# A change to a kernel

A Trainium2 kernel in Tile for eight cores. Each change is traced through the code before it is run; then its result is given, and at the end why.

## The inputs

From the reference program:

~~~python
D_MODEL = 1024
BATCH = 1
SEQ = 256
DEPTH = 2
CHUNK = 64
Q_BLOCK = 128
FOX_HEADS = 4
FOX_HEAD_DIM = 64
SB_HEADS = 4
SB_HEAD_DIM = 64
GDN_HEADS = 4
GDN_KEY_DIM = 128
GDN_VAL_DIM = 128
CONV_WIDTH = 4
FOX_W = FOX_HEADS * FOX_HEAD_DIM
SB_W = SB_HEADS * SB_HEAD_DIM
GDN_KW = GDN_HEADS * GDN_KEY_DIM
GDN_VW = GDN_HEADS * GDN_VAL_DIM
MIX_W = FOX_W + SB_W + GDN_VW
N_BRANCH = 3
FFN_HIDDEN = 2816
N_SUBLAYERS = 3
IN_SIZES = (FOX_W, FOX_W, FOX_W, FOX_HEADS,
            SB_W, SB_W, SB_W,
            2 * GDN_KW + GDN_VW, GDN_HEADS, GDN_HEADS,
            GDN_VW,
            N_BRANCH * D_MODEL)
IN_COLS = sum(IN_SIZES)
DEEPNORM_ALPHA = (2.0 * DEPTH) ** 0.25
DEEPNORM_BETA = (8.0 * DEPTH) ** -0.25
LN_EPS = 1e-5
RMS_EPS = 1e-6
kernel_name = 'hybrid_fox_sb_gdn_macaron_deepnorm'
_drawn_inputs = setup_float32
def setup_float32(seed: int = 0) -> dict:
    key = jax.random.key(0)
    ks = jax.random.split(key, 20)
    f32 = jnp.float32
    def nrm(k, shape, s):
        return jax.random.normal(k, shape, f32) * s
    x = nrm(ks[0], (BATCH, SEQ, D_MODEL), 1.0)
    c = nrm(ks[1], (BATCH, D_MODEL), 1.0)
    w_ada = nrm(ks[2], (DEPTH, D_MODEL, N_SUBLAYERS * 3 * D_MODEL), 0.2 * D_MODEL ** -0.5)
    b_ada = nrm(ks[3], (DEPTH, N_SUBLAYERS * 3 * D_MODEL), 0.02)
    ln_g = 1.0 + nrm(ks[4], (DEPTH, N_SUBLAYERS, D_MODEL), 0.02)
    ln_b = nrm(ks[5], (DEPTH, N_SUBLAYERS, D_MODEL), 0.02)
    ffn_w_up = nrm(ks[6], (DEPTH, 2, D_MODEL, 2 * FFN_HIDDEN), D_MODEL ** -0.5)
    ffn_w_down = nrm(ks[7], (DEPTH, 2, FFN_HIDDEN, D_MODEL), DEEPNORM_BETA * FFN_HIDDEN ** -0.5)
    w_in = nrm(ks[8], (DEPTH, D_MODEL, IN_COLS), D_MODEL ** -0.5)
    b_forget = jax.random.uniform(ks[9], (DEPTH, FOX_HEADS), f32, 1.0, 5.0)
    conv_w = nrm(ks[10], (DEPTH, CONV_WIDTH, 2 * GDN_KW + GDN_VW), CONV_WIDTH ** -0.5)
    gdn_a_log = jnp.log(jax.random.uniform(ks[11], (DEPTH, GDN_HEADS), f32, 1.0, 16.0))
    dt = jnp.exp(jax.random.uniform(ks[12], (DEPTH, GDN_HEADS), f32, math.log(1e-3), math.log(1e-1)))
    gdn_dt_bias = dt + jnp.log(-jnp.expm1(-dt))
    gdn_norm_g = 1.0 + nrm(ks[13], (DEPTH, GDN_VAL_DIM), 0.02)
    w_branch = jnp.concatenate([nrm(ks[14], (DEPTH, FOX_W, D_MODEL), FOX_W ** -0.5),
                                nrm(ks[15], (DEPTH, SB_W, D_MODEL), SB_W ** -0.5),
                                nrm(ks[16], (DEPTH, GDN_VW, D_MODEL), GDN_VW ** -0.5)], axis=1)
    w_o = nrm(ks[17], (DEPTH, D_MODEL, D_MODEL), DEEPNORM_BETA * D_MODEL ** -0.5)
    return {'x': x, 'c': c, 'w_ada': w_ada, 'b_ada': b_ada, 'ln_g': ln_g, 'ln_b': ln_b,
            'ffn_w_up': ffn_w_up, 'ffn_w_down': ffn_w_down, 'w_in': w_in, 'b_forget': b_forget,
            'conv_w': conv_w, 'gdn_a_log': gdn_a_log, 'gdn_dt_bias': gdn_dt_bias,
            'gdn_norm_g': gdn_norm_g, 'w_branch': w_branch, 'w_o': w_o}
def setup_float32(seed=0):
    import zlib
    import numpy as np
    out = dict(_drawn_inputs(seed))
    spreads = {}
    factors = {'b_ada': 3.203, 'gdn_norm_g': 8.0}
    for name, (base, spread) in spreads.items():
        noise = np.random.default_rng([zlib.crc32(name.encode()), seed]).standard_normal(out[name].shape)
        drawn = base * np.exp(spread * noise) if base else spread * noise
        out[name] = __import__('jax').numpy.asarray(drawn.astype(out[name].dtype))
    for name, factor in factors.items():
        out[name] = (out[name] * factor).astype(out[name].dtype)
    return out
def setup_inputs():
    return {k: jnp.asarray(v).astype(jnp.bfloat16) for k, v in setup_float32(0).items()}
~~~

## The kernel

This version passes the check below. Parts that the changes do not touch are left out, as marked.

~~~python
import numpy as np
import ml_dtypes
from concourse import mybir
import concourse.bass as bass
BF = mybir.dt.bfloat16
F32 = mybir.dt.float32
AF = mybir.ActivationFunctionType
OP = mybir.AluOpType
AX = mybir.AxisListType
GROUP = [list(range(8))]
ALL8 = ("core_a", "core_b", "hbm")
H4 = ("core_a", "core_b")
# ... lines 13 to 16 left out
HID = 352
GATE_COLS = 3596
# ... lines 19 to 28 left out
def _const_tables():
    i = np.arange(128)[:, None]
    j = np.arange(128)[None, :]
    ident = np.eye(128)
# ... lines 33 to 40 left out
    cb = np.concatenate(cols, axis=1).astype(ml_dtypes.bfloat16)
# ... lines 42 to 44 left out
    am = np.concatenate([fox, sbm], axis=2).astype(ml_dtypes.bfloat16)
# ... lines 46 to 54 left out
def kernel(tc, ins, outs):
    nc = tc.nc
    PE, V, A, P, SP = nc.tensor, nc.vector, nc.scalar, nc.gpsimd, nc.sync
    out = outs[0]
    pid = nc.partition_id()
    head = pid // 2
    half = pid % 2
    cb_np, am_np, sel_np = _const_tables()
    cb_d = nc.inline_tensor(cb_np, name="cbtab")
# ... lines 64 to 70 stand in the diff
        cin = wt.tile([128, 8], BF, name="cin")
        vr = wt.tile([32, 128], BF, name="vr")
        br = wt.tile([72, 2, 128], BF, name="br")
        lnr = wt.tile([96, 128], BF, name="lnr")
        cb = wt.tile([128, 13 * 128], BF, name="cb")
        am = wt.tile([128, 512], BF, name="am")
        selc = wt.tile([128, 16], F32, name="selc")
# ... lines 78 to 122 stand in the diff
            c = wt.tile([128, 4, 128], BF, name=f"wcc{l}")
            o = wt.tile([128, 1024], BF, name=f"wo{l}")
# ... lines 125 to 173 stand in the diff
        lm1 = cb[:, 640:768]
        def lmt(n):
            return cb[:, 768 + 128 * n:896 + 128 * n]
        def two(ap):
            return ap.unsqueeze(1).broadcast_to([128, 2, 128])
        sc = wk.tile([128, 8], BF, name="sc")
        A.activation(out=sc[:], in_=cin[:], func=AF.Silu)
        def to_cols(src, n, name):
            pv = psum((128, 1024), BF)
            PE.transpose(pv[:, 0:n], src, ident[0:n, 0:n])
            t = wk.tile([128, n], F32, name=name)
            V.tensor_copy(t[:], pv[:, 0:n])
            return t
        def own(src, n, name):
            t = wk.tile([128, n], F32, name=name)
            V.tensor_copy(t[:].unsqueeze(2), src[:, 0:8 * n].rearrange("p (a b) -> p a b", b=8)[:, :, bass.ds(pid, 1)])
# ... lines 190 to 249 stand in the diff
            return sca[i + 1][:, 0:1] if i < 5 else ln_g(5)
        def all_gather(out_ap, in_ap, pattern):
            with tc.collective(replica_groups=GROUP, shared_outs=[out_ap], sems=1) as cc:
                (s,) = cc.sems
                inc = cc.remote_dma_broadcast_einops(out_ap, in_ap, remote_sem=s, repeat=pattern)
                cc.wait_inc(s, inc, acquire=[out_ap])
        def all_to_all(out_ap, in_ap):
            with tc.collective(replica_groups=GROUP, shared_outs=[out_ap], sems=1) as cc:
                (s,) = cc.sems
                inc = cc.remote_dma_broadcast_einops(out_ap, in_ap, remote_sem=s, rearrange="R p S f -> S p R f")
                cc.wait_inc(s, inc, acquire=[out_ap])
        def awb_rows(i, w, ncols, name):
            t = rot.tile([33, ncols], BF, name=name, tag="awb" + str(ncols), bufs=1)
            st = abst[i]
            for c0 in range(0, ncols, 512):
                n = min(512, ncols - c0)
                ps = psum()
                for k in range(8):
                    PE.matmul(ps[0:33, 0:n], lhsT=st[:, k, :], rhs=w[:, k, c0:c0 + n], start=(k == 0), stop=(k == 7))
                A.copy(out=t[:, c0:c0 + n], in_=ps[0:33, 0:n])
            return t
        pm0 = psum()
        for j in range(2):
            for k in range(8):
                PE.matmul(pm0[:, j:j + 1], lhsT=wada_a[:, k, j, :], rhs=sc[:, k:k + 1], start=(j == 0 and k == 0), stop=(j == 1 and k == 7))
        m0 = wk.tile([128, 2], F32, name="m0")
        V.tensor_tensor(out=m0[:], in0=pm0[:, 0:2], in1=bo[:], op=OP.add)
        V.tensor_scalar(out=m0[:, 1:2], in0=m0[:, 1:2], scalar1=1.0, scalar2=None, op0=OP.add)
        px = psum((128, 1024), BF)
        for t in range(2):
            PE.transpose(px[:, 128 * t:128 * t + 128], xs[:, t, :], ident)
        ax = rot.tile([128, 256], F32, name="ax", tag="ax")
        A.mul(out=ax[:], in_=px[:, 0:256], mul=ALPHA)
        zb = rot.tile([128, 256], BF, name="za", tag="za")
# ... lines 284 to 293 stand in the diff
            V.tensor_tensor(out=st[:, 8:10], in0=st[:, 0:2], in1=st[:, 0:2], op=OP.mult)
            V.tensor_tensor(out=st[:, 4:6], in0=st[:, 2:4], in1=st[:, 8:10], op=OP.subtract)
            V.tensor_scalar(out=st[:, 4:6], in0=st[:, 4:6], scalar1=LN_EPS, scalar2=None, op0=OP.max)
            A.activation(out=st[:, 10:12], in_=st[:, 4:6], func=AF.Ln)
            A.activation(out=st[:, 6:8], in_=st[:, 10:12], func=AF.Exp, scale=-0.5)
            if i < 6:
                dg = rot.tile([128, 2, 128], F32, name="dg", tag="dg", bufs=1)
                for t in range(2):
                    V.tensor_scalar(out=dg[:, t, :], in0=identf[:], scalar1=st[:, 6 + t:7 + t], scalar2=None, op0=OP.mult)
                pb = psum()
                PE.matmul(pb[:, 0:256], lhsT=onesf[:], rhs=dg[:].rearrange("p t n -> p (t n)"), start=True, stop=True)
                rb = rot.tile([128, 256], F32, name="rb", tag="rb")
# ... lines 306 to 312 left out
            ms = rot.tile([33, 256], BF, name="ms", tag="ms")
# ... lines 314 to 326 left out
        for q in range(2):
            t = wk.tile([128, 2, 33], BF, name=f"mst{q}")
            P.memset(t[:], 0.0)
            msts.append(t)
        identf = wk.tile([128, 128], F32, name="identf")
# ... lines 332 to 344 stand in the diff
                with tc.collective(replica_groups=GROUP, shared_outs=[rec[:]], sems=1) as cc:
                    inc = cc.remote_dma_broadcast_einops(rec[:], pay[:], remote_sem=cc.sems[0], rearrange="R p S f -> S p R f")
                    cc.wait_inc(cc.sems[0], inc, acquire=[rec[:]])
            else:
                dst = adar[ada_l]
                with tc.collective(replica_groups=GROUP, shared_outs=[rec[:], dst[:]], sems=2) as cc:
                    inc2 = cc.remote_dma_broadcast_einops(dst[:], adap[ada_l][:], remote_sem=cc.sems[1], repeat="R p f -> S p R f")
                    inc = cc.remote_dma_broadcast_einops(rec[:], pay[:], remote_sem=cc.sems[0], rearrange="R p S f -> S p R f")
                    cc.wait_inc(cc.sems[1], inc2, acquire=[dst[:]])
                    cc.wait_inc(cc.sems[0], inc, acquire=[rec[:]])
# ... lines 355 to 363 stand in the diff
            P.tensor_scalar(out=axa[:], in0=ax[:], scalar1=a_next(i), scalar2=None, op0=OP.mult)
            za = rot.tile([128, 256], BF, name="za", tag="za")
            V.scalar_tensor_tensor(out=za[:], in0=ys[:, 0:256], scalar=s2a[:], in1=axa[:], op0=OP.mult, op1=OP.add)
# ... lines 367 to 387 stand in the diff
            t = rot.tile([128, 256], F32, name="axt", tag="axt")
            P.tensor_tensor(out=t[:], in0=z[:], in1=rb[:], op=OP.mult)
            V.tensor_tensor(out=t[:], in0=t[:], in1=nb[:, 0:256], op=OP.add)
            gb = wk.tile([128, 2], F32, name=f"gb{i}")
            P.tensor_scalar(out=gb[:, 0:1], in0=ln_g(i), scalar1=ALPHA, scalar2=None, op0=OP.mult)
            P.tensor_scalar(out=gb[:, 1:2], in0=ln_b(i), scalar1=ALPHA, scalar2=None, op0=OP.mult)
            n = rot.tile([128, 256], F32, name="ax", tag="ax")
            P.tensor_scalar(out=n[:], in0=t[:], scalar1=gb[:, 0:1], scalar2=gb[:, 1:2], op0=OP.mult, op1=OP.add)
# ... lines 396 to 432 stand in the diff
                    PE.matmul(yp[j // 2][:, 256 * (j % 2):256 * (j % 2) + 256], lhsT=wd[0:sz, k, 128 * j:128 * j + 128],
                              rhs=hs[k][0:sz], start=(k == 0 and j % 2 == 0), stop=(k == 2 and j % 2 == 1))
            if norm is not None:
                return yp, st, rb
            return yp
        def mixer_consts(l):
            c = {}
            ea = wk.tile([128, 1], F32, name=f"ea{l}")
            A.activation(out=ea[:], in_=alog_raw[:, l:l + 1], func=AF.Exp)
            sl = wk.tile([128, 6], F32, name=f"sl{l}")
# ... lines 443 to 453 left out
            P.memset(gx[:, :, 0:3], 0.0)
            qz = wk.tile([128, 2, 128], BF, name=f"qz{l}")
            P.memset(qz[:], 0.0)
            vz = wk.tile([128, 2, 2, 128], BF, name=f"vz{l}")
            P.memset(vz[:], 0.0)
            return dict(S=S, dgc=dgc, bs=bs, rows=rows, gx=gx, qz=qz, vz=vz)
        def mixer(l, U, awb, aws, st, ms, rb, c):
            w, ws = win[l], wsc[l]
            S, rows, gx, qz, vz = c["S"], c["rows"], c["gx"], c["qz"], c["vz"]
            s_a, s_b, s_g, s_f, s_lb, s_ng = (S[0:97, v, :] for v in range(6))
            def wtile(shape, dt, name):
                return rot.tile(shape, dt, name=name, tag="m_" + name, bufs=1)
            def proj(col):
                ps = psum()
                for k in range(8):
                    PE.matmul(ps[:, 0:256], lhsT=w[:, k, col:col + 128], rhs=U[:, k, :], start=(k == 0), stop=False)
                PE.matmul(ps[:, 0:256], lhsT=awb[:, col:col + 128], rhs=ms[:], start=False, stop=True)
                return ps
# ... lines 472 to 478 stand in the diff
            V.tensor_scalar(out=y[:], in0=y[:], scalar1=c["bs"][0:65], scalar2=selc[0:65, 6:7], op0=OP.add, op1=OP.mult)
            sil = []
            for t, col in enumerate((0, 128, 256)):
                ps = proj(col)
                V.tensor_tensor(out=gx[:, t, 3:259], in0=ps[:, 0:256], in1=rb, op=OP.mult)
# ... lines 484 to 539 left out
            V.tensor_tensor(out=v2(X), in0=v2(tmp2), in1=two(ident), op=OP.add)
            V.tensor_tensor(out=v2(tmp), in0=v2(LT), in1=two(lmt(0)), op=OP.mult)
            V.tensor_tensor(out=v2(XT), in0=v2(tmp), in1=two(ident), op=OP.add)
            cts = []
            for n in range(1, 7):
                ct = wtile([128, 256], BF, f"ct{n}")
                (V if n == 1 else P).tensor_tensor(out=v2(ct), in0=v2(LT), in1=two(lmt(n)), op=OP.mult)
                cts.append(ct)
            pk2 = proj(384)
            kT = wtile([128, 256], BF, "kT")
            V.tensor_tensor(out=kT[:], in0=pk2[:, 0:256], in1=rb, op=OP.mult)
            pq2 = proj(512)
            hs = bass.ds(half * 128, 128)
            V.scalar_tensor_tensor(out=qz[0:64, 0, :], in0=pq2[0:64, hs], scalar=0.125, in1=rb[0:64, hs], op0=OP.mult, op1=OP.mult)
            V.scalar_tensor_tensor(out=qz[64:128, 1, :], in0=pq2[64:128, hs], scalar=0.125, in1=rb[64:128, hs], op0=OP.mult, op1=OP.mult)
            for t in range(2):
                pvt = psum()
                for k in range(8):
                    PE.matmul(pvt[:, 0:128], lhsT=U[:, k, 128 * t:128 * t + 128], rhs=w[:, k, 640:768], start=(k == 0), stop=False)
                PE.matmul(pvt[:, 0:128], lhsT=ms[:, 128 * t:128 * t + 128], rhs=awb[:, 640:768], start=False, stop=True)
                for a in range(2):
                    A.activation(out=vz[:, t, a, 64 * a:64 * a + 64], in_=pvt[:, 64 * a:64 * a + 64], func=AF.Copy, scale=st[:, 6 + t:7 + t])
            for n in range(6):
                pT = psum()
                for t in range(2):
                    s_ = slice(128 * t, 128 * t + 128)
                    PE.matmul(pT[:, s_], lhsT=cts[n][:, s_], rhs=X[:, s_], start=True, stop=True)
                T = rot.tile([128, 256], BF, name="T", tag="T")
                V.tensor_copy(T[:], pT[:, 0:256])
                pXT = psum()
                PE.matmul(pXT[:, 0:256], lhsT=ident, rhs=XT[:], start=True, stop=False)
# ... lines 571 to 677 left out
            c0, c1 = slice(0, 128), slice(128, 256)
# ... lines 679 to 686 left out
            pst = psum()
# ... lines 688 to 700 left out
            A.activation(out=osq[:], in_=po[:, hs], func=AF.Square)
            og = wtile([128, 128], F32, "og")
            V.tensor_tensor(out=og[:], in0=po[:, hs], in1=ge[:, hs], op=OP.mult)
            pms = psum()
            PE.matmul(pms[:, 0:128], lhsT=ones, rhs=osq[:], start=True, stop=True)
            rs = wtile([128, 128], F32, "rs")
            V.scalar_tensor_tensor(out=rs[:], in0=pms[:, 0:128], scalar=1.0 / 128, in1=eq[:], op0=OP.mult, op1=OP.add)
            A.activation(out=rs[:], in_=rs[:], func=AF.Ln)
# ... lines 709 to 715 stand in the diff
                py = psum()
                for hh in range(4):
                    PE.matmul(py[:, 0:256].rearrange("p (b n) -> p b n", b=2), lhsT=wb[:, hh, :], rhs=orec[:, 2 * hh:2 * hh + 2, a, :], start=(hh == 0), stop=(hh == 3))
                ys.append(py)
            ma = wtile([128, 256], F32, "ma")
            mb = wtile([128, 256], F32, "mb")
            V.scalar_tensor_tensor(out=ma[:], in0=gts[0][:], scalar=1.0, in1=ys[0][:, 0:256], op0=OP.add, op1=OP.mult)
            V.scalar_tensor_tensor(out=mb[:], in0=gts[1][:], scalar=1.0, in1=ys[1][:, 0:256], op0=OP.add, op1=OP.mult)
            P.tensor_tensor(out=ma[:], in0=ma[:], in1=mb[:], op=OP.add)
            mc = wtile([128, 256], F32, "mc")
            V.scalar_tensor_tensor(out=mc[:], in0=gts[2][:], scalar=1.0, in1=ys[2][:, 0:256], op0=OP.add, op1=OP.mult)
            mg = wtile([128, 256], BF, "mg")
            V.tensor_tensor(out=mg[:], in0=ma[:], in1=mc[:], op=OP.add)
            yp = [psum() for _ in range(4)]
            for j in range(8):
                PE.matmul(yp[j // 2][:, 256 * (j % 2):256 * (j % 2) + 256], lhsT=wo[l][:, 128 * j:128 * j + 128], rhs=mg[:], start=True, stop=True)
            return yp
        def rows_of(i):
            if i == 6:
# ... lines 735 to 746 stand in the diff
            awb, aws = aw
# ... lines 748 to 763 stand in the diff
            for hh in range(2):
                ps = psum()
                for r in range(4):
                    PE.matmul(ps[:, 128 * r:128 * r + 128], lhsT=U[:, 4 * hh + r, 128 * t:128 * t + 128], rhs=ident, start=(r == 0), stop=False)
                PE.matmul(ps[:], lhsT=ms[:, 128 * t:128 * t + 128], rhs=gbf[0:33, 512 * hh:512 * hh + 512], start=False, stop=True)
                if hh == 0:
                    A.activation(out=ot[:, t, 512 * hh:512 * hh + 512], in_=ps[:], func=AF.Copy, scale=st[:, 6 + t:7 + t])
# ... lines 771 to 773 left out
~~~

## The check

Each version is built for the chip and then run in the instruction-level simulator with its race detector on. The run must end, and the outputs must be finite and agree with the reference within bounds. A version can fail by a data race, a semaphore race, a deadlock, NaN or inf, wrong values, a read of memory that it has not written, or a refusal by the build. The simulator fills memory that was never written with NaN and refuses most reads of bytes that still belong to an earlier tile. Tile gives a tile its slot at its first write; tiles of one tag take their slots in the order in which the code first writes them, while other ready work may be reordered; a deadlock over slots is found when the kernel is built.

## Change 1, to the kernel above

~~~diff
--- before.py
+++ after.py
@@ -64,7 +64,8 @@
     am_d = nc.inline_tensor(am_np, name="amtab")
     sel_d = nc.inline_tensor(sel_np, name="seltab")
     with tc.sbuf_pool(name="wt", bufs=1) as wt, tc.sbuf_pool(name="wk", bufs=1) as wk, \
-         tc.sbuf_pool(name="rot", bufs=2) as rot, tc.psum_pool(name="ps", bufs=8) as psp:
+         tc.sbuf_pool(name="rot", bufs=2) as rot, tc.psum_pool(name="ps", bufs=8) as psp, \
+         tc.manual_schedule(engines={mybir.EngineType.Activation, mybir.EngineType.SP}):
         def psum(shape=(128, 512), dt=F32):
             return psp.tile(list(shape), dt, name="ps", tag="ps")
         xs = wt.tile([128, 2, 128], BF, name="xs")
@@ -78,45 +79,53 @@
         scr = wt.tile([128, 2, 12], BF, name="scr")
         V.memset(vr[:], 0.0)
         SP.dma_start(out=cin[:], in_=ins["c"][0].rearrange("(p k) -> p k", p=128))
-        wada_a = wt.tile([128, 8, 2, 128], BF, name="wada_a")
-        wada = [wt.tile([128, 8, 896 + 256 * l], BF, name=f"wada{l}", tag="wada", bufs=1) for l in range(1)]
+        wada_a = wt.tile([128, 8, 2, 128], BF, name="wada_a", tag="wada1", bufs=1)
+        wada = [wt.tile([128, 8, n], BF, name=f"wada{q}", tag=f"wada{q // 2}", bufs=1) for q, n in enumerate((384, 512, 1152))]
         wsrc = [ins["w_ada"][l].rearrange("(p k) n -> p k n", p=128) for l in range(2)]
         for j in range(2):
             SP.dma_start(out=wada_a[:, :, j, :], in_=wsrc[0][:, :, bass.ds(pid * 128 + 1024 * j, 128)])
         A.dma_start(out=cb[:, 0:128], in_=cb_d[:, 0:128])
         A.dma_start(out=xs[:], in_=ins["x"][0].rearrange("(t p) d -> p t d", p=128))
-        for l in range(2):
-            A.dma_start(out=br[:, l, :], in_=ins["b_ada"][l].rearrange("(j n) -> j n", n=128))
+        A.dma_start(out=br[:, 0, :], in_=ins["b_ada"][0].rearrange("(j n) -> j n", n=128))
         A.dma_start(out=selc[:], in_=sel_d[:, :])
-        A.dma_start(out=lnr[0:48, :], in_=ins["ln_g"].rearrange("l s (j n) -> (l s j) n", n=128))
-        A.dma_start(out=lnr[48:96, :], in_=ins["ln_b"].rearrange("l s (j n) -> (l s j) n", n=128))
         wup, wdn, win, wsc, wfa, wsb, wcc, wo = {}, {}, {}, {}, {}, {}, {}, {}
+        ev = [None]
+        def gate(inst):
+            ev[0] = inst
+        def ld(out, in_):
+            i = SP.dma_start(out=out, in_=in_)
+            if ev[0] is not None:
+                tc.add_manual_dep(i.ins, ev[0].ins.name, mybir.DependencyInfo(mybir.DependencyClass.Sync, mybir.DependencyReason.DATA), reason="load window")
+                ev[0] = None
         def load_up(l, f):
             t = wt.tile([128, 8, 2 * HID], BF, name="wup", tag="wup", bufs=2)
             src = ins["ffn_w_up"][l, f].rearrange("(k p) n -> p k n", p=128)
-            SP.dma_start(out=t[:, :, 0:HID], in_=src[:, :, bass.ds(pid * HID, HID)])
-            SP.dma_start(out=t[:, :, HID:], in_=src[:, :, bass.ds(pid * HID + 8 * HID, HID)])
+            ld(t[:, :, 0:HID], src[:, :, bass.ds(pid * HID, HID)])
+            ld(t[:, :, HID:], src[:, :, bass.ds(pid * HID + 8 * HID, HID)])
             wup[(l, f)] = t
         def load_down(l, f):
             t = wt.tile([128, 3, 1024], BF, name="wdn", tag="wdn", bufs=2)
             src = ins["ffn_w_down"][l, f]
-            SP.dma_start(out=t[:, 0:2, :], in_=src[0:256].rearrange("(k p) n -> p k n", p=128))
-            SP.dma_start(out=t[0:96, 2, :], in_=src[256:352])
+            ld(t[:, 0:2, :], src[0:256].rearrange("(k p) n -> p k n", p=128))
+            ld(t[0:96, 2, :], src[256:352])
             wdn[(l, f)] = t
-        def load_in(l):
-            t = wt.tile([128, 8, 1280], BF, name="win", tag="win", bufs=1)
-            s = wt.tile([128, 8, 65], BF, name="wsc", tag="wsc", bufs=2)
+        def load_in(l, part):
             src = ins["w_in"][l].rearrange("(k p) n -> p k n", p=128)
-            P.memset(s[:], 0.0)
-            for dst, col in ((0, 2052), (128, 1540), (256, 2564)):
-                SP.dma_start(out=t[:, :, dst:dst + 128], in_=src[:, :, bass.ds(head * 128 + col, 128)])
+            if part == 0:
+                t = wt.tile([128, 8, 1280], BF, name="win", tag="win", bufs=1)
+                s = wt.tile([128, 8, 65], BF, name="wsc", tag="wsc", bufs=2)
+                P.memset(s[:], 0.0)
+                win[l], wsc[l] = t, s
+            t = win[l]
+            if part < 2:
+                for dst, col in (((0, 2052), (128, 1540)), ((256, 2564),))[part]:
+                    ld(t[:, :, dst:dst + 128], src[:, :, bass.ds(head * 128 + col, 128)])
+                return
             for dst, col in ((384, 256), (448, 1028), (512, 0), (576, 772), (640, 512), (704, 1284)):
-                SP.dma_start(out=t[:, :, dst:dst + 64], in_=src[:, :, bass.ds(head * 64 + col, 64)])
-            SP.dma_start(out=t[:, :, 768:896], in_=src[:, :, bass.ds(head * 128 + 3084, 128)])
+                ld(t[:, :, dst:dst + 64], src[:, :, bass.ds(head * 64 + col, 64)])
+            ld(t[:, :, 768:896], src[:, :, bass.ds(head * 128 + 3084, 128)])
             for g in range(3):
-                SP.dma_start(out=t[:, :, 896 + 128 * g:1024 + 128 * g],
-                             in_=src[:, :, bass.ds(pid * 128 + GATE_COLS + 1024 * g, 128)])
-            win[l], wsc[l] = t, s
+                ld(t[:, :, 896 + 128 * g:1024 + 128 * g], src[:, :, bass.ds(pid * 128 + GATE_COLS + 1024 * g, 128)])
         def load_out(l):
             a = wt.tile([128, 4, 128], BF, name=f"wfa{l}")
             b = wt.tile([128, 4, 128], BF, name=f"wsb{l}")
@@ -125,49 +134,65 @@
             P.memset(a[64:128], 0.0)
             P.memset(b[0:64], 0.0)
             br = ins["w_branch"][l]
-            SP.dma_start(out=a[0:64], in_=br[0:256].rearrange("(h p) n -> p h n", p=64))
-            SP.dma_start(out=b[64:128], in_=br[256:512].rearrange("(h p) n -> p h n", p=64))
-            SP.dma_start(out=c[:], in_=br[512:1024].rearrange("(h p) n -> p h n", p=128))
-            SP.dma_start(out=o[:], in_=ins["w_o"][l])
+            ld(a[0:64], br[0:256].rearrange("(h p) n -> p h n", p=64))
+            ld(b[64:128], br[256:512].rearrange("(h p) n -> p h n", p=64))
+            ld(c[:], br[512:1024].rearrange("(h p) n -> p h n", p=128))
+            ld(o[:], ins["w_o"][l])
             wfa[l], wsb[l], wcc[l], wo[l] = a, b, c, o
         load_up(0, 0)
-        SP.dma_start(out=cb[:, 128:], in_=cb_d[:, 128:])
-        SP.dma_start(out=selc[:], in_=sel_d[:, :])
-        SP.dma_start(out=am[:], in_=am_d[bass.ds(half, 1)].rearrange("o p k -> (o p) k"))
         gbf = wt.tile([128, 1024], BF, name="gbf")
         bias_raw = wt.tile([128, 2], BF, name="bias_raw")
         alog_raw = wt.tile([128, 2], BF, name="alog_raw")
         P.memset(gbf[:], 0.0)
         P.memset(bias_raw[:], 0.0)
         P.memset(alog_raw[:], 0.0)
-        load_down(0, 0)
-        SP.dma_start(out=wada[0][:], in_=wsrc[0][:, :, bass.ds(pid * 896 + 2048, 896)])
-        for l in range(2):
-            wrow = ins["w_in"][l, bass.ds(pid * 128, 128)]
-            A.dma_start(out=scr[:, l, 0:4], in_=wrow[:, 768:772])
-            A.dma_start(out=scr[:, l, 4:12], in_=wrow[:, 3076:3084])
-        for l in range(2):
-            for t in range(3):
-                SP.dma_start(out=vr[12 * l + 4 * t:12 * l + 4 * t + 4, :],
-                             in_=ins["conv_w"][l][:, bass.ds(head * 128 + 512 * t, 128)])
-        SP.dma_start(out=vr[24:26, :], in_=ins["gdn_norm_g"][:, :])
-        SP.dma_start(out=bias_raw[0:1, :], in_=ins["b_forget"].rearrange("l o -> o l"))
-        SP.dma_start(out=bias_raw[64:65, :], in_=ins["gdn_dt_bias"].rearrange("l o -> o l"))
-        SP.dma_start(out=alog_raw[64:65, :], in_=ins["gdn_a_log"].rearrange("l o -> o l"))
-        load_in(0)
-        load_out(0)
-        load_up(0, 1)
-        wada.append(wt.tile([128, 8, 1152], BF, name="wada1", tag="wada", bufs=1))
-        SP.dma_start(out=wada[1][:], in_=wsrc[1][:, :, bass.ds(pid * 1152, 1152)])
-        load_down(0, 1)
-        load_up(1, 0)
-        load_down(1, 0)
-        load_in(1)
-        load_out(1)
-        load_up(1, 1)
-        load_down(1, 1)
-        SP.dma_start(out=gbf[0:1, :], in_=ins["ln_g"][1, 2:3, :])
-        SP.dma_start(out=gbf[32:33, :], in_=ins["ln_b"][1, 2:3, :])
+        def load_w0():
+            for l in range(2):
+                wrow = ins["w_in"][l, bass.ds(pid * 128, 128)]
+                ld(scr[:, l, 0:4], wrow[:, 768:772])
+                ld(scr[:, l, 4:12], wrow[:, 3076:3084])
+            load_down(0, 0)
+            ld(wada[0][:], wsrc[0][:, :, bass.ds(pid * 384 + 2048, 384)])
+            load_in(0, 0)
+            ld(lnr[0:48, :], ins["ln_g"].rearrange("l s (j n) -> (l s j) n", n=128))
+            ld(lnr[48:96, :], ins["ln_b"].rearrange("l s (j n) -> (l s j) n", n=128))
+            ld(br[:, 1, :], ins["b_ada"][1].rearrange("(j n) -> j n", n=128))
+            for l in range(2):
+                for t in range(3):
+                    ld(vr[12 * l + 4 * t:12 * l + 4 * t + 4, :], ins["conv_w"][l][:, bass.ds(head * 128 + 512 * t, 128)])
+            ld(vr[24:26, :], ins["gdn_norm_g"][:, :])
+            ld(bias_raw[0:1, :], ins["b_forget"].rearrange("l o -> o l"))
+            ld(bias_raw[64:65, :], ins["gdn_dt_bias"].rearrange("l o -> o l"))
+            ld(alog_raw[64:65, :], ins["gdn_a_log"].rearrange("l o -> o l"))
+            ld(cb[:, 128:], cb_d[:, 128:])
+            ld(am[:], am_d[bass.ds(half, 1)].rearrange("o p k -> (o p) k"))
+            ld(gbf[0:1, :], ins["ln_g"][1, 2:3, :])
+            ld(gbf[32:33, :], ins["ln_b"][1, 2:3, :])
+        def loads_after(what, inst):
+            gate(inst)
+            if what == ("U", 0):
+                load_w0()
+            elif what == ("A2A", 0):
+                load_in(0, 1)
+            elif what == ("U", 1):
+                load_in(0, 2)
+                load_out(0)
+                ld(wada[1][:], wsrc[0][:, :, bass.ds(pid * 512 + 5120, 512)])
+                load_up(0, 1)
+                load_down(0, 1)
+                load_up(1, 0)
+            elif what == ("U", 2):
+                ld(wada[2][:], wsrc[1][:, :, bass.ds(pid * 1152, 1152)])
+            elif what == ("U", 3):
+                load_down(1, 0)
+                load_in(1, 0)
+                load_in(1, 1)
+            elif what == ("U", 4):
+                load_in(1, 2)
+                load_out(1)
+                load_up(1, 1)
+                load_down(1, 1)
+            ev[0] = None
         ident = cb[:, 0:128]
         ones = cb[:, 128:256]
         m_l, m_lt, m_it = cb[:, 256:384], cb[:, 384:512], cb[:, 512:640]
@@ -190,60 +215,62 @@
             return t
         bc0 = to_cols(br[:, 0, :], 72, "bc0")
         bo = own(bc0, 2, "bo")
-        lnc, lno = None, None
         def ln_g(i):
             return lno[:, i:i + 1]
         def ln_b(i):
             return lno[:, 6 + i:7 + i]
         sca = {}
         abst = {}
-        payw = [19, 9]
         adap, adar = {}, {}
-        def ada_cols(l):
-            n = 7 + 2 * l
+        AG_ = ((0, 16, 3), (0, 40, 4), (1, 0, 9))
+        modt = [wk.tile([128, 9, 8], F32, name=f"mod{l}") for l in range(2)]
+        def ada_cols(q):
+            l, c0, n = AG_[q]
             ps = psum()
             for j in range(n):
                 for k in range(8):
-                    PE.matmul(ps[:, j:j + 1], lhsT=wada[l][:, k, 128 * j:128 * j + 128], rhs=sc[:, k:k + 1], start=(j == 0 and k == 0), stop=(j == n - 1 and k == 7))
-            t = wk.tile([128, payw[l]], F32, name=f"adap{l}")
+                    PE.matmul(ps[:, j:j + 1], lhsT=wada[q][:, k, 128 * j:128 * j + 128], rhs=sc[:, k:k + 1], start=(j == 0 and k == 0), stop=(j == n - 1 and k == 7))
+            w = n + (12 if q == 0 else 0)
+            t = wk.tile([128, w], F32, name=f"adap{q}")
             V.tensor_copy(t[:, 0:n], ps[:, 0:n])
-            if l == 0:
-                V.tensor_copy(t[:, 7:19].bitcast(BF), scr[:].rearrange("p l n -> p (l n)"))
-            adap[l] = t
-            adar[l] = wk.tile([128, 8, payw[l]], F32, name=f"adar{l}")
-        def ada_use(l):
-            n = 7 + 2 * l
-            mod = wk.tile([128, 9, 8], F32, name=f"mod{l}")
+            if q == 0:
+                P.tensor_copy(t[:, n:].bitcast(BF), scr[:].rearrange("p l n -> p (l n)"))
+            adap[q] = t
+            adar[q] = wk.tile([128, 8, w], F32, name=f"adar{q}")
+        def ada_use(q):
+            l, c0, n = AG_[q]
+            subs = ((1,), (2,), (0, 1, 2))[q]
+            mod = modt[l]
             mf = mod[:].rearrange("p a b -> p (a b)")
-            bc = bc0 if l == 0 else bc1
-            rv = adar[l][:, :, 0:n]
-            V.tensor_tensor(out=mf[:, 72 - 8 * n:].rearrange("p (r j) -> p r j", r=8), in0=rv, in1=bc[:, 72 - 8 * n:72].rearrange("p (r j) -> p r j", r=8), op=OP.add)
-            if l == 0:
-                V.memset(mf[:, 0:16], 0.0)
-            mo = own(mf, 9, f"mo{l}")
-            t = wk.tile([128, 3, 4], F32, name=f"sca{l}")
-            V.tensor_scalar(out=t[:, :, 2], in0=mo[:, 2::3], scalar1=0.5, scalar2=0.5, op0=OP.mult, op1=OP.add)
-            s0 = 1 - l
-            if l == 0:
-                V.memset(t[:, 0, 0:1], 0.0)
-            for s in range(s0, 3):
-                V.scalar_tensor_tensor(out=t[:, s, 0:1], in0=mo[:, 3 * s + 1:3 * s + 2], scalar=1.0, in1=ln_g(3 * l + s - 1), op0=OP.add, op1=OP.mult)
-            for s in range(3):
-                sca[3 * l + s] = t[:, s, :]
-            m1 = wk.tile([128, 3, 8], F32, name=f"m1p{l}")
-            st = wk.tile([128, 3, 8, 33], BF, name=f"abst{l}")
-            P.memset(st[:], 0.0)
-            p0 = 3 * l - 1
-            g = lnc[:, 8 * (p0 + s0):8 * (p0 + 3)].rearrange("p (a b) -> p a b", b=8)
-            b = lnc[:, 48 + 8 * (p0 + s0):48 + 8 * (p0 + 3)].rearrange("p (a b) -> p a b", b=8)
-            P.tensor_scalar(out=m1[:], in0=mod[:, 1::3, :], scalar1=1.0, scalar2=None, op0=OP.add)
-            P.tensor_tensor(out=st[:, s0:3, :, 0], in0=m1[:, s0:3], in1=g, op=OP.mult)
-            P.tensor_tensor(out=m1[:, s0:3], in0=m1[:, s0:3], in1=b, op=OP.mult)
-            P.tensor_tensor(out=st[:, s0:3, :, 32], in0=m1[:, s0:3], in1=mod[:, 3 * s0::3, :], op=OP.add)
-            for s in range(s0, 3):
-                abst[3 * l + s] = st[:, s]
+            bc = bcs[l]
+            sl = slice(c0, c0 + 8 * n)
+            V.tensor_tensor(out=mf[:, sl].rearrange("p (r j) -> p r j", r=8), in0=adar[q][:, :, 0:n], in1=bc[:, sl].rearrange("p (r j) -> p r j", r=8), op=OP.add)
+            w0, nw = c0 // 8, n
+            mo = wk.tile([128, n], F32, name=f"mo{q}")
+            V.tensor_copy(mo[:].unsqueeze(2), mod[:, w0:w0 + n, bass.ds(pid, 1)])
+            for w in range(w0, w0 + n):
+                i = 3 * l + w // 3
+                if i not in sca:
+                    sca[i] = wk.tile([128, 3], F32, name=f"sca{i}")
+                if w % 3 == 1:
+                    V.scalar_tensor_tensor(out=sca[i][:, 0:1], in0=mo[:, w - w0:w - w0 + 1], scalar=1.0, in1=ln_g(i - 1), op0=OP.add, op1=OP.mult)
+                elif w % 3 == 2:
+                    V.tensor_scalar(out=sca[i][:, 2:3], in0=mo[:, w - w0:w - w0 + 1], scalar1=0.5, scalar2=0.5, op0=OP.mult, op1=OP.add)
+            for s in subs:
+                i = 3 * l + s
+                st = absts[i]
+                t = wk.tile([128, 8], F32, name=f"m1p{i}")
+                P.tensor_scalar(out=t[:], in0=mod[:, 3 * s + 1, :], scalar1=1.0, scalar2=None, op0=OP.add)
+                P.tensor_tensor(out=st[:, :, 0], in0=t[:], in1=lnc[:, 8 * i - 8:8 * i], op=OP.mult)
+                P.tensor_tensor(out=t[:], in0=t[:], in1=lnc[:, 40 + 8 * i:48 + 8 * i], op=OP.mult)
+                P.tensor_tensor(out=st[:, :, 32], in0=t[:], in1=mod[:, 3 * s, :], op=OP.add)
+                abst[i] = st
+        absts = {}
+        for i in range(1, 6):
+            absts[i] = wk.tile([128, 8, 33], BF, name=f"abst{i}")
+            P.memset(absts[i][:], 0.0)
         def pick_scalars(l):
-            rec = adar[0][:, :, 7:19].bitcast(BF)
+            rec = adar[0][:, :, 3:15].bitcast(BF)
             for q, row in enumerate((0, 32, 64)):
                 P.tensor_copy(wsc[l][:, :, row:row + 1], rec[:, :, bass.ds(head + 12 * l + 4 * q, 1)])
         def a_next(i):
@@ -284,10 +311,6 @@
         V.tensor_scalar(out=zb[:], in0=px[:, 0:256], scalar1=m0[:, 1:2], scalar2=m0[:, 0:1], op0=OP.mult, op1=OP.add)
         U = rot.tile([128, 8, 256], BF, name="U", tag="U")
         all_gather(U[:], zb[:], "R p f -> S p R f")
-        lnc = to_cols(lnr[:], 96, "lnc")
-        lno = own(lnc, 12, "lno")
-        bc1 = to_cols(br[:, 1, :], 72, "bc1")
-        vc = to_cols(vr[:], 32, "vc")
         def norm_terms(i, strec):
             st = wk.tile([128, 12], F32, name=f"st{i}")
             V.tensor_reduce(out=st[:, 0:4], in_=strec[:].rearrange("p r f -> p f r"), axis=AX.X, op=OP.add)
@@ -332,13 +355,14 @@
         onesf = wk.tile([128, 128], F32, name="onesf")
         P.tensor_copy(identf[:], ident)
         P.memset(onesf[:], 1.0)
-        def finish(i, yparts, ax, ada_l, rows_fn, last_set):
+        stc = wk.tile([128, 2], BF, name="stc")
+        P.memset(stc[:, 0:1], -1.0 / 1024)
+        P.memset(stc[:, 1:2], 1.0 / 1024)
+        def finish(i, yparts, ax, ada_l, rows_fn, _u):
             pay = rot.tile([128, 8, 256], BF, name="pay", tag="pay", bufs=1)
             for q in range(4):
-                if q % 2 == 0:
-                    A.copy(out=pay[:, 2 * q:2 * q + 2, :], in_=yparts[q][:].rearrange("p (a n) -> p a n", a=2))
-                else:
-                    V.tensor_copy(pay[:, 2 * q:2 * q + 2, :], yparts[q][:].rearrange("p (a n) -> p a n", a=2))
+                A.copy(out=pay[:, 2 * q, :], in_=yparts[q][:, 0:256])
+                V.tensor_copy(pay[:, 2 * q + 1, :], yparts[q][:, 256:512])
             A.preload_act_table_set("natural_log_exp_and_others")
             rec = rot.tile([128, 8, 256], BF, name="rec", tag="rec", bufs=1)
             if ada_l is None:
@@ -355,9 +379,11 @@
                 ada_use(ada_l)
                 if ada_l == 0:
                     pick_scalars(0)
+            aw = rows_fn() if ada_l is None or ada_l == 1 else None
             ys = psum()
             for r in range(8):
-                PE.matmul(ys[:, 0:256], lhsT=ident, rhs=rec[:, r, :], start=(r == 0), stop=(r == 7))
+                mm = PE.matmul(ys[:, 0:256], lhsT=ident, rhs=rec[:, r, :], start=(r == 0), stop=(r == 7))
+            loads_after(("A2A", i), mm)
             s2a = wk.tile([128, 1], F32, name=f"s2a{i}")
             V.tensor_tensor(out=s2a[:], in0=sca[i][:, 2:3], in1=a_next(i), op=OP.mult)
             axa = rot.tile([128, 256], F32, name="axa", tag="axa")
@@ -367,21 +393,23 @@
             U = rot.tile([128, 8, 256], BF, name="U", tag="U")
             strec = rot.tile([128, 8, 4], F32, name="strec", tag="strec")
             z = rot.tile([128, 256], F32, name="z", tag="z")
-            z2 = rot.tile([128, 256], F32, name="z2", tag="z2")
+            zb = rot.tile([128, 2, 256], BF, name="zb", tag="zb")
             sp = rot.tile([128, 4], F32, name="stpay", tag="stpay")
+            V.scalar_tensor_tensor(out=zb[:, 0, :], in0=ys[:, 0:256], scalar=sca[i][:, 2:3], in1=ax[:], op0=OP.mult, op1=OP.add)
+            V.tensor_tensor(out=zb[:, 1, :], in0=zb[:, 0, :], in1=zb[:, 0, :], op=OP.mult)
+            pst = psum()
+            for a in range(2):
+                for t in range(2):
+                    PE.matmul(pst[:, 2 * a + t:2 * a + t + 1], lhsT=zb[:, a, 128 * t:128 * t + 128], rhs=stc[:, a:a + 1], start=(a + t == 0), stop=(a + t == 2))
+            V.tensor_tensor(out=sp[:], in0=pst[:, 0:4], in1=selc[:, 10:14], op=OP.add)
             V.scalar_tensor_tensor(out=z[:], in0=ys[:, 0:256], scalar=sca[i][:, 2:3], in1=ax[:], op0=OP.mult, op1=OP.add)
-            A.activation(out=z2[:], in_=z[:], func=AF.Square)
-            pst = psum()
-            for a, src in enumerate((z, z2)):
-                for t in range(2):
-                    PE.matmul(pst[:, 2 * a + t:2 * a + t + 1], lhsT=src[:, 128 * t:128 * t + 128], rhs=selc[:, 8 + a:9 + a], start=(a + t == 0), stop=(a + t == 2))
-            V.tensor_tensor(out=sp[:], in0=pst[:, 0:4], in1=selc[:, 10:14], op=OP.add)
             with tc.collective(replica_groups=GROUP, shared_outs=[U[:], strec[:]], sems=2) as cc:
                 inc = cc.remote_dma_broadcast_einops(U[:], za[:], remote_sem=cc.sems[0], repeat="R p f -> S p R f")
                 inc2 = cc.remote_dma_broadcast_einops(strec[:], sp[:], remote_sem=cc.sems[1], repeat="R p f -> S p R f")
                 cc.wait_inc(cc.sems[0], inc, acquire=[U[:]])
                 cc.wait_inc(cc.sems[1], inc2, acquire=[strec[:]])
-            aw = rows_fn()
+            if aw is None:
+                aw = rows_fn()
             return U, strec, z, aw
         def next_ax(i, z, rb, st):
             nb = mean_bc(st)
@@ -396,37 +424,53 @@
             return n
         TILES = ((0, 128), (128, 128), (256, 96))
         def ffn(l, f, U, awb, norm):
-            w, wd = wup[(l, f)], wdn[(l, f)]
-            pre = []
-            for off, sz in TILES:
+            w = wup[(l, f)]
+            hs = []
+            for n, (off, sz) in enumerate(TILES):
+                pre = []
                 for base in (0, HID):
                     ps = psum()
                     for k in range(8):
-                        PE.matmul(ps[0:sz, 0:256], lhsT=w[:, k, base + off:base + off + sz], rhs=U[:, k, :],
-                                  start=(k == 0), stop=(k == 7 and awb is None))
+                        mm = PE.matmul(ps[0:sz, 0:256], lhsT=w[:, k, base + off:base + off + sz], rhs=U[:, k, :],
+                                       start=(k == 0), stop=(k == 7 and awb is None))
+                        if k == 0 and n == 0 and base == 0:
+                            loads_after(("U", 3 * l + f * 2), mm)
                     pre.append(ps)
-            if norm is not None:
-                st, ms, rb = norm()
-            A.preload_act_table_set("silu_and_others")
-            hs = []
-            for n, (off, sz) in enumerate(TILES):
-                g, u = pre[2 * n:2 * n + 2]
-                if awb is not None:
-                    for ps, base in ((g, 0), (u, HID)):
-                        PE.matmul(ps[0:sz, 0:256], lhsT=awb[:, base + off:base + off + sz], rhs=ms[:], start=False, stop=True)
-                sg = rot.tile([128, 256], BF, name="sg", tag="sg")
-                h = rot.tile([128, 256], BF, name=f"h{off}", tag=f"h{off}")
-                if awb is None:
-                    A.activation(out=sg[0:sz], in_=g[0:sz, 0:256], func=AF.Silu)
-                    V.tensor_tensor(out=h[0:sz], in0=u[0:sz, 0:256], in1=sg[0:sz], op=OP.mult)
+                if n == 0:
+                    P0 = pre
+                    if norm is None:
+                        A.preload_act_table_set("silu_and_others")
+                        todo = ((0, P0),)
+                    else:
+                        todo = ()
+                elif n == 1:
+                    if norm is not None:
+                        st, ms, rb = norm()
+                        A.preload_act_table_set("silu_and_others")
+                        todo = ((0, P0), (1, pre))
+                    else:
+                        todo = ((1, pre),)
                 else:
-                    tg = rot.tile([128, 256], F32, name="tg", tag="tg")
-                    tu = rot.tile([128, 256], BF, name="tu", tag="tu")
-                    V.tensor_tensor(out=tg[0:sz], in0=g[0:sz, 0:256], in1=rb[0:sz], op=OP.mult)
-                    A.activation(out=sg[0:sz], in_=tg[0:sz], func=AF.Silu)
-                    V.tensor_tensor(out=tu[0:sz], in0=u[0:sz, 0:256], in1=rb[0:sz], op=OP.mult)
-                    V.tensor_tensor(out=h[0:sz], in0=tu[0:sz], in1=sg[0:sz], op=OP.mult)
-                hs.append(h)
+                    todo = ((2, pre),)
+                for m, (g, u) in todo:
+                    off_, sz_ = TILES[m]
+                    if awb is not None:
+                        for ps, base in ((g, 0), (u, HID)):
+                            PE.matmul(ps[0:sz_, 0:256], lhsT=awb[:, base + off_:base + off_ + sz_], rhs=ms[:], start=False, stop=True)
+                    sg = rot.tile([128, 256], BF, name="sg", tag="sg")
+                    h = rot.tile([128, 256], BF, name=f"h{off_}", tag=f"h{off_}")
+                    if awb is None:
+                        A.activation(out=sg[0:sz_], in_=g[0:sz_, 0:256], func=AF.Silu)
+                        V.tensor_tensor(out=h[0:sz_], in0=u[0:sz_, 0:256], in1=sg[0:sz_], op=OP.mult)
+                    else:
+                        tg = rot.tile([128, 256], F32, name="tg", tag="tg")
+                        tu = rot.tile([128, 256], BF, name="tu", tag="tu")
+                        V.tensor_tensor(out=tg[0:sz_], in0=g[0:sz_, 0:256], in1=rb[0:sz_], op=OP.mult)
+                        A.activation(out=sg[0:sz_], in_=tg[0:sz_], func=AF.Silu)
+                        V.tensor_tensor(out=tu[0:sz_], in0=u[0:sz_, 0:256], in1=rb[0:sz_], op=OP.mult)
+                        V.tensor_tensor(out=h[0:sz_], in0=tu[0:sz_], in1=sg[0:sz_], op=OP.mult)
+                    hs.append(h)
+            wd = wdn[(l, f)]
             yp = [psum() for _ in range(4)]
             for k, (off, sz) in enumerate(TILES):
                 for j in range(8):
@@ -472,7 +516,9 @@
             A.preload_act_table_set("silu_and_others")
             pr = psum()
             for k in range(8):
-                PE.matmul(pr[0:65, 0:256], lhsT=ws[:, k, :], rhs=U[:, k, :], start=(k == 0), stop=False)
+                mm = PE.matmul(pr[0:65, 0:256], lhsT=ws[:, k, :], rhs=U[:, k, :], start=(k == 0), stop=False)
+                if k == 0:
+                    loads_after(("U", 3 * l + 1), mm)
             PE.matmul(pr[0:65, 0:256], lhsT=aws[:, :], rhs=ms[:], start=False, stop=True)
             y = wtile([65, 256], F32, "y")
             V.tensor_tensor(out=y[:], in0=pr[0:65, 0:256], in1=rb[0:65], op=OP.mult)
@@ -709,7 +755,7 @@
             A.activation(out=rs[:], in_=rs[:], func=AF.Exp, scale=-0.5)
             A.preload_act_table_set("silu_and_others")
             V.tensor_tensor(out=opay[:, 1, :], in0=og[:], in1=rs[:], op=OP.mult)
-            orec = rot.tile([128, 8, 2, 128], BF, name="orec", tag="orec", bufs=1)
+            orec = rot.tile([128, 8, 2, 128], BF, name="orec", tag="rec", bufs=1)
             all_gather(orec[:].rearrange("p r a n -> p r (a n)"), opay[:].rearrange("p a n -> p (a n)"), "R p f -> S p R f")
             ys = []
             for wb, a in ((wfa[l], 0), (wsb[l], 0), (wcc[l], 1)):
@@ -735,12 +781,19 @@
                 return None, None
             l, s = divmod(i, 3)
             if s == 1:
+                if l == 1:
+                    pick_scalars(1)
                 return awb_rows(i, win[l], 1280, f"awb{i}"), awb_rows(i, wsc[l], 65, f"aws{i}")
             return awb_rows(i, wup[(l, s // 2)], 2 * HID, f"awb{i}"), None
+        yp = ffn(0, 0, U, None, None)
         ada_cols(0)
-        yp = ffn(0, 0, U, None, None)
+        lnc = to_cols(lnr[:], 96, "lnc")
+        lno = own(lnc, 12, "lno")
+        bo0 = own(bc0, 9, "bo0")
+        bcs = [bc0, to_cols(br[:, 1, :], 72, "bc1")]
+        vc = to_cols(vr[:], 32, "vc")
+        sca[0] = wk.tile([128, 3], F32, name="sca0")
         U, strec, z, aw = finish(0, yp, ax, 0, lambda: rows_of(1), None)
-        pick_scalars(1)
         mc = {0: mixer_consts(0)}
         for i in range(1, 6):
             l, s = divmod(i, 3)
@@ -748,16 +801,15 @@
             if s == 1:
                 st, ms, rb = norm_terms(i, strec)
                 ax = next_ax(i - 1, z, rb, st)
-                with tc.manual_schedule(engines={mybir.EngineType.Activation}):
-                    yp = mixer(l, U, awb, aws, st, ms, rb[:], mc[l])
+                yp = mixer(l, U, awb, aws, st, ms, rb[:], mc[l])
             else:
                 yp, st, rb = ffn(l, s // 2, U, awb, lambda: norm_terms(i, strec))
                 ax = next_ax(i - 1, z, rb, st)
-            if i == 1:
-                ada_cols(1)
+            if i in (1, 2):
+                ada_cols(i)
             if i == 2:
                 mc[1] = mixer_consts(1)
-            U, strec, z, aw = finish(i, yp, ax, 1 if i == 1 else None, lambda: rows_of(i + 1), None)
+            U, strec, z, aw = finish(i, yp, ax, i if i in (1, 2) else None, lambda: rows_of(i + 1), None)
         st, ms, _ = norm_terms(6, strec)
         ot = rot.tile([128, 2, 1024], BF, name="ot", tag="pay", bufs=1)
         for t in range(2):
~~~

### Trace

1. The hunks in order.
 - Pools: `tc.manual_schedule` over Activation and SP now spans the whole kernel.
 - Loads: `wada_a` moves to tag `wada1`. `wada` becomes three tiles of 384, 512 and 1152 columns on tags `wada0`, `wada0`, `wada1`. The second `br` row and `lnr` leave the Activation queue. `ld` and `gate` add a manual dependency to the first DMA of a group. `load_in` is split into parts 0, 1 and 2.
 - `load_w0` and `loads_after` place the loads behind the events ("U", i) and ("A2A", 0).
 - `ada_cols` and `ada_use`: three groups `AG_`, with `modt`, `sca` tiles [128, 3], and `absts` tiles zeroed on Pool.
 - `lnc`, `lno`, `bc1` and `vc` move after `ffn(0, 0, ...)`.
 - `finish`: new bf16 `stc`, the `pay` copies split by engine, `rows_fn` sometimes earlier, and a bf16 `zb` for the statistics.
 - `ffn`: PSUM groups are consumed earlier. `orec` moves to tag `rec`. `pick_scalars(1)` moves into `rows_of`. The main loop calls `ada_cols` for i in (1, 2).

2. The modulation indices. For q=0, c0=16 and n=3, so w runs 2, 3, 4. w=2 writes `sca[0][:, 2:3]` into the tile made before `finish(0)`, and w=4 writes `sca[1][:, 0:1]`. For q=1, c0=40 and n=4, so w runs 5 to 8: `sca[1]` column 2, then `sca[2]` columns 0 and 2. For q=2, w runs 0 to 8 and fills `sca[3]` to `sca[5]`. `finish(0)` reads `sca[0]` column 2 and `sca[1]` column 0. `finish(1)` reads `sca[1]` column 2 and `sca[2]` column 0. `finish(2)` reads `sca[2]` column 2 and `sca[3]` column 0. Each comes from the `ada_use` earlier in the same call or in an earlier one. Groups of `mod` agree: sublayer 1 takes windows 3 and 4, sublayer 2 takes 6 and 7. The payload of q=0 is 3+12=15 wide, and `pick_scalars` reads 3:15. These agree.

3. Could `ada_cols(0)`, `to_cols(lnr[:], ...)` or `to_cols(br[:, 1, :], ...)` read data not yet loaded? `ffn(0, 0, ...)` now comes first in the code. Its first matmul calls `loads_after(("U", 0), mm)`, which runs `load_w0()`. That traces the DMAs into `scr`, `wdn`, `wada[0]`, `lnr`, `br[:, 1]`, `vr`, `cb[:, 128:]`, `am` and `gbf`. All readers follow in program order, and `wd = wdn[(l, f)]` is looked up after the loop. Tile's access tracking then orders them.

4. The slots. `wada[1]` is loaded at ("U", 1) and needs `wada[0]` released, which `ada_cols(0)` read earlier. `wada[2]` at ("U", 2) needs `wada_a`, whose last reader is the `pm0` group. `wup` and `wdn` have two slots. `load_up(1, 0)` at ("U", 1) replaces (0, 0), whose readers are past. `load_down(1, 0)` at ("U", 3) replaces wdn(0, 0). The gates point at matmuls already traced, so none waits on later work. No cycle is seen.

5. Can the `win` parts be read before they are loaded? The parts:
 - part 0, inside `load_w0`, at ("U", 0): columns 0:256 of `win[0]`;
 - part 1, at ("A2A", 0): columns 256:384;
 - part 2, at ("U", 1): columns 384:1280.
 ("U", 1) is raised only in `mixer`, by `loads_after(("U", 3 * l + 1), mm)` after the first matmul of `pr`.
 The readers in the mixer, `proj(384)`, `proj(512)` and the value matmuls among them, stand later than that matmul and see the load.

6. The other reader of `win[0]` is `rows_of(1)`, which gives `awb_rows(i, win[l], 1280, f"awb{i}")`. It is called from `finish(0)`, where `ada_l` is 0, so the early form is skipped and `if aw is None: aw = rows_fn()` runs at the end of `finish(0)`. `mixer(0, ...)` starts only after that, in the loop at i=1.
 The loop `for c0 in range(0, ncols, 512)` is unchanged:
 - c0=0, n=512: `rhs=w[:, k, 0:512]`; 0:384 are loaded, 384:512 are not.
 - c0=512, n=512: columns 512:1024, none loaded.
 - c0=1024, n=256: columns 1024:1280, none loaded.
 So 896 of the 1280 columns have no earlier write.

7. Does a line close this? In the version before, `load_in(0)` wrote all ten column groups near the top. Here no other call of `load_in(0, 2)` is printed, and its only call is under `elif what == ("U", 1)`. `win` has its own tag with `bufs=1`, and `win[0]` is the first tile of the tag. The slot is taken by part 0, and the columns beyond 384 have never been written under any name. Could the DMA simply run early on SP? It is traced after the matmuls that read those bytes, so Tile sees a write after a read and holds the DMA until the reads are done. The gate also ties its first DMA to the first mixer matmul. PE writes PSUM in issue order, as the Trainium skill's PSUM page says, and `pr` stands behind the `awb` matmuls in the code. No schedule that keeps the traced dependencies loads the bytes first.

8. The same happens a layer later. `finish(3)` calls `rows_of(4)` at ada_l None, while only parts 0 and 1 of `win[1]` have been issued at ("U", 3). Columns 384:1280 still belong to `win[0]` in that slot. Part 2 waits for ("U", 4) in the mixer.

9. What would the bad bytes do? NaN-filled columns feed the 33-row product, since all 128 contraction rows of `rhs` are read, and `A.copy` moves the result to `awb`. `proj(384)` adds `awb[:, 384:512]` against `ms`. NaN is the consequence; the read of unwritten `win` is its source and comes first.

10. Remaining places, briefly. `stc` is memset on Pool before use. `zb` and `stc` are both bf16, and -1/1024 is exact. In `pst` each of the four columns is one matmul, with start only at the first, so the cleared bits make the others overwrite. `ffn` at norm None consumes P0 after the first tile and `ms` is unused. With a norm, `norm()` runs at n=1, before the row terms. `orec` on tag `rec` comes after the previous `rec` has been read by the `ys` matmuls, so the slot frees.

11. Forecast: the certain fault is the `awb_rows` read of `win[0]` columns 384:1280 in `finish(0)`, ahead of the only load that writes them. It is met early, on every schedule, before the stale read of step 8. The version should fail by a read of memory never written, with NaN as the next most likely name for it.

Verdict before the run: it reads memory that it has not written, or goes out of bounds (chance of passing: 4 in 100).

### Result

The version read memory that it had not written, or went out of bounds.

~~~text
concourse.bass_interp.WorkerFailure: Worker process crashed during simulation: 3 (exit code 1), 4 (exit code 1), 5 (exit code 1), 6 (exit code 1), 7 (exit code 1), 8 (exit code 1)
Worker 3 raised RuntimeError: Attempt to read data for sbuf tensor win_219 (id: 43) accessed memory that's partially uninitialized
(The other workers' errors are in this exception's `raised`, and on stderr.)
~~~

## Trying a fix

Step 6 found it: worker 3's tensor win_219 is `win[0]`, whose columns 384:1280 `rows_of(1)` reads in `finish(0)` before `load_in(0, 2)`. Step 8 names the same slip for `win[1]`. Part 2 must be loaded at ("A2A", 0) and ("U", 3), before each `rows_fn()`.

~~~diff
--- before.py
+++ after.py
@@ -175,6 +175,6 @@
             elif what == ("A2A", 0):
                 load_in(0, 1)
+                load_in(0, 2)
             elif what == ("U", 1):
-                load_in(0, 2)
                 load_out(0)
                 ld(wada[1][:], wsrc[0][:, :, bass.ds(pid * 512 + 5120, 512)])
@@ -188,6 +188,6 @@
                 load_in(1, 0)
                 load_in(1, 1)
+                load_in(1, 2)
             elif what == ("U", 4):
-                load_in(1, 2)
                 load_out(1)
                 load_up(1, 1)
~~~

All ten column groups of each `win` are now written before `awb_rows` reads them: in `finish(0)` the event stands ahead of the late `rows_fn()`, and ("U", 3) precedes `finish(3)`. The readers of `win[0]` are past by then, so its single slot frees. No tile is added. The remaining risk is a second fault that the early stop hid, in the new SP order, the shared `rec` tag or the bf16 statistics. Chance of passing: 77 in 100.

The patched version passed the check.

The run confirms that loading part 2 ahead of `awb_rows` cures the fault; the patched version was not run on a chip. The hunk for `win[1]` was not tested alone. The patch gives up part 2's own later window. The cause's "must" is too strong: ("U", 0) also precedes the read. The forecast's "ten column groups" are ten blocks of 128 columns, written by 3 + 6 + 1 + 3 = 13 DMAs.

## Why change 1 failed

The rule comes from the message (here the read of unwritten bytes was refused) and from the code's trace order: a load traced after its reader is a later write and cannot feed it. Before the change, `load_in(0)` and `load_in(1)` wrote the whole of each tile ahead of every reader in the code.

A chip's result would be harmed too: the code reads whatever SBUF held, so 896 columns of `awb` would be wrong (not run).

The trace in hindsight. The forecast was right, by the real cause. Steps 5 to 7 decided it, and they hold.

Step 7's "ten column groups" holds only as ten blocks of 128 columns: the old `load_in` issued 13 DMAs into `win`.

Step 8's second fault, stale columns of `win[1]`, never showed in a run: the first read stopped the failing version, and the patched version mends both layers at once. Its pass, which keeps the slots and statistics of steps 4 and 10, also bears those steps out in the simulator.

To carry over. When a weight load is split and its parts deferred behind later events, list every reader of the tile, including helpers called early for the next stage, and compare the columns each reads with the parts traced before it.
